# A change to a kernel

A Trainium2 kernel in raw Bass. Each change is traced through the code before it is run; then its result is given, and at the end why.

## The inputs

From the reference program:

~~~python
D_MODEL = 1024
BATCH = 1
SEQ = 128
DEPTH = 2
DEC_BATCH = 1
DEC_SEQ = 256
PAST_LEN = 128
GRID_W = 64
N_MIXERS = 2
N_DIFF = (DEPTH + 1) // 2
N_MLA = DEPTH // 2
N_MOD = 9
D_FF = 2816
DIFF_HEADS = 8
DIFF_HD = 64
DIFF_VD = 2 * DIFF_HD
MLA_HEADS = 16
MLA_NOPE = 64
MLA_ROPE = 32
MLA_QK = MLA_NOPE + MLA_ROPE
MLA_VD = 64
Q_RANK = 768
KV_RANK = 256
ROPE_THETA = 10000.0
EPS = 1e-6
Q_BLOCK = 128
DIFF_SCALE = DIFF_HD ** -0.5
MLA_SCALE = MLA_QK ** -0.5
kernel_name = "diffmla_macaron_adaln_prefix_step"
~~~

The reference program's inputs, by name, type and shape:

~~~text
x_prompt: float32 [1, 128, 1024]
x_sample: float32 [1, 256, 1024]
c: float32 [1, 1024]
cache_diff_k: float32 [1, 1, 128, 8, 2, 64]
cache_diff_v: float32 [1, 1, 128, 8, 128]
cache_mla_ckv: float32 [1, 1, 128, 256]
cache_mla_kpe: float32 [1, 1, 128, 32]
c_ctx: float32 [1024]
w_mod: float32 [2, 1024, 9216]
b_mod: float32 [2, 9216]
norm_g: float32 [2, 3, 1024]
ffn_w_in: float32 [2, 2, 1024, 5632]
ffn_w_out: float32 [2, 2, 2816, 1024]
diff_w_qkv: float32 [1, 1024, 3072]
diff_q_norm: float32 [1, 64]
diff_k_norm: float32 [1, 64]
diff_lambda: float32 [1, 4, 64]
diff_subln: float32 [1, 128]
diff_w_o: float32 [1, 1024, 1024]
mla_w_down: float32 [1, 1024, 1056]
mla_q_a_norm: float32 [1, 768]
mla_kv_a_norm: float32 [1, 256]
mla_w_q_up: float32 [1, 768, 1536]
mla_w_kv_up: float32 [1, 256, 2048]
mla_q_norm: float32 [1, 96]
mla_k_norm: float32 [1, 96]
mla_w_o: float32 [1, 1024, 1024]
~~~

## The kernel

This version passes the check below. Parts that the changes do not touch are left out, as marked.

~~~python
import math
from contextlib import ExitStack
import concourse.bass as bass
from concourse import mybir
import numpy as np
F32 = mybir.dt.float32
F32R = mybir.dt.float32r
ALU = mybir.AluOpType
ACT = mybir.ActivationFunctionType
AX = mybir.AxisListType
D = 1024
FF = 2816
P = 128
KD = D // P
KF = FF // P
T = 384
TX = T + 4
LAT = slice(0, 256)
CTX = slice(256, 384)
SEGS = ((0, CTX), (1, LAT))
NB = T // P
EPS = 1e-6
DEPTH = 2
DIFF_HEADS, DIFF_HD, DIFF_VD = 8, 64, 128
MLA_HEADS, NOPE, ROPE, MLA_VD = 16, 64, 32, 64
QK = NOPE + ROPE
# ... lines 27 to 35 left out
PHASE = {}
# ... lines 37 to 41 left out
SLOTS = 3
MODS = DEPTH * 9 * KD
FIRST_MODS = 2 * KD
WM_SLOTS = 5
# ... lines 46 to 49 left out
def mods_before(name, f, m):
    n = 0
    for g in range(4):
        for ph, count in (("in", KF), ("out", 2 * KD)):
            for j in range(count):
                if (ph, g, j) == (name, f, m):
                    return n
                n += mod_units(ph, g, j)
    return n
# ... lines 59 to 67 left out
def build_step(nc, d, o):
    ctx = ExitStack()
    with ctx:
        def sem(name):
            return ctx.enter_context(nc.semaphore(name))
        def sb(name, shape, dt=F32, where=ctx):
            return where.enter_context(nc.sbuf_tensor(name, shape, dt))
# ... lines 75 to 82 left out
        hf = sb("hf", [P, 4, T])
# ... lines 84 to 86 left out
        sqacc = sb("sqacc", [P, T])
# ... lines 88 to 91 left out
        modc = sb("modc", [P, DEPTH * 72, 2])
        bmod = sb("bmod", [P, DEPTH * 72, 2])
        norm_g = sb("norm_g", [P, 6, KD, 2])
        gmul = sb("gmul", [P, KD, 2])
        gres = sb("gres", [P, KD, 2])
        ones = sb("ones", [P, P])
        ident = sb("ident", [P, P])
# ... lines 99 to 110 left out
        gm = sb("gm", [P, 2, QK])
# ... lines 112 to 121 left out
        early = ExitStack()
        cond = sb("cond", [P, 2, D], where=early)
        ffn = ExitStack()
        wm = sb("wm", [P, WM_SLOTS, D], where=ffn)
# ... lines 126 to 132 stand in the diff
        with ExitStack() as part:
            sb("below_xg", [P, 3, T], where=part)
# ... lines 135 to 158 left out
        with ExitStack() as part:
# ... lines 160 to 180 left out
            with ExitStack() as part2:
# ... lines 182 to 185 left out
                with ExitStack() as part3:
                    me = sb("me", [P, 3, ROW], where=part3)
# ... lines 188 to 193 stand in the diff
        x_in = sem("x_in")
        params_in = sem("params_in")
# ... lines 196 to 198 left out
        y_done = sem("y_done")
        w_loaded = [sem(f"w_loaded{i}") for i in range(SLOTS)]
# ... lines 201 to 207 stand in the diff
        cond_ready = sem("cond_ready")
        out_ready = sem("out_ready")
        x_squared = sem("x_squared")
        x_done = sem("x_done")
        sq_added = sem("sq_added")
        mod_step = sem("mod_step")
        ss_ready = sem("ss_ready")
        var_ready = sem("var_ready")
        rstd_ready = sem("rstd_ready")
        bc_ready = sem("bc_ready")
        h_tmp = sem("h_tmp")
        h_lat = sem("h_lat")
        h_ctx = sem("h_ctx")
        h_hi_done = sem("h_hi_done")
        h_lo_done = sem("h_lo_done")
        gains = sem("gains")
        shift_ready = sem("shift_ready")
        xg_hi_done = sem("xg_hi_done")
        xg_lo_done = sem("xg_lo_done")
        xg_used = sem("xg_used")
        rb_ready = sem("rb_ready")
# ... lines 229 to 302 left out
            return arr[i] if name in ("in", "out", "wo") else arr
        norms = [("in", 0), ("qkv", 0), ("in", 1), ("in", 2), ("down", 0), ("in", 3)]
# ... lines 305 to 310 stand in the diff
            return KD * DEFER[n] + k + 1
        def temp(n, k):
            return hn[:, k % 3, :] if n in DEFER else hf[:, k % 4, :]
        def bank_pair(m):
            return (0, 4, 2)[m % 3]
        RES_BASE = {ph: KD * n for n, ph in enumerate(residuals)}
        C_BANK = (0, 1, 2, 6, 7, 3, 6, 7)
        def mdst(t):
            if t < 12:
                return mqT[:, 4 * (t // 3):4 * (t // 3) + 4, (t % 3) * P:(t % 3 + 1) * P]
            g, slot = divmod(t - 12, 4)
            return mkT[0:QK, 4 * g:4 * g + 4, slot * P:(slot + 1) * P]
        def ddst(t):
            if t < 6:
                return dqT[:, 4 * (t // 3):4 * (t // 3) + 4, (t % 3) * P:(t % 3 + 1) * P]
            g, slot = divmod(t - 6, 4)
# ... lines 327 to 334 left out
        def wm_loads(q):
            return 16 * (q // WM_SLOTS + 1)
        block = ctx.enter_context(nc.Block())
        @block.sync
        def _(sp):
            def load(n, name, i, at):
                slot, width = n % SLOTS, PHASE[name, i][2]
                if n >= SLOTS:
                    sp.wait_ge(panel_used, n - SLOTS + 1)
                sp.dma_start(w_raw[:, slot, 0:width], src_of(name, i)[at]).then_inc(w_loaded[slot], 16)
# ... lines 345 to 360 stand in the diff
                base = PHASE[name, i][0]
                if (name, i) == ("in", 1):
                    sp.wait_ge(out_done, 16)
                for m in range(count):
# ... lines 365 to 372 left out
            assert asked == MODS
            for k in range(0, KD, 2):
                sp.wait_ge(x_done, RES_BASE["out", 3] + k + 2)
                sp.dma_start(o["yT"][k:k + 2].rearrange("k p t -> p k t"), x[:, k:k + 2, :]).then_inc(y_done, 16)
# ... lines 377 to 382 stand in the diff
            nc.gpsimd.affine_select(out=ident[:], in_=ident[:], compare_op=ALU.not_equal, fill=1.0, base=0,
                                    pattern=[[-1, P]], channel_multiplier=1).then_inc(pool_consts, 1)
            def norm(n):
                pool.wait_ge(var_ready, n + 1)
                nc.gpsimd.tensor_tensor(rstd[:], var[:], nhalf[:, 0:NB], ALU.pow).then_inc(rstd_ready, 1)
# ... lines 388 to 418 left out
        def _(act):
            def high(n):
                name, i, width = PANEL[n]
                slot = n % SLOTS
                act.wait_ge(w_loaded[slot], 16 * (n // SLOTS + 1))
                if n >= SLOTS:
                    act.wait_ge(panel_used, n - SLOTS + 1)
                nc.scalar.activation(w_hi[:, slot, 0:width], w_raw[:, slot, 0:width], ACT.Copy).then_inc(w_hi_done, 1)
            def high_of(name, i, k):
                high(PHASE[name, i][0] + k)
            def latents(n, k, gm, shift):
                act.wait_ge(h_tmp, KD * n + k + 1)
                nc.scalar.activation(temp(n, k)[:, LAT], temp(n, k)[:, LAT], ACT.Identity, bias=shift,
                                     scale=gm).then_inc(h_lat, 1)
            def contexts(n, k, gm, shift):
                act.wait_ge(h_tmp, KD * n + k + 1)
                nc.scalar.activation(temp(n, k)[:, CTX], temp(n, k)[:, CTX], ACT.Identity, bias=shift,
                                     scale=gm).then_inc(h_ctx, 1)
            def h_high(n, k):
                act.wait_ge(h_lat, KD * n + k + 1)
                act.wait_ge(h_ctx, KD * n + k + 1)
                nc.scalar.activation(h_hi[:, k, :], temp(n, k), ACT.Copy).then_inc(h_hi_done, 1)
            def norm(n, layer, part):
                shift = 72 * layer + 24 * part
# ... lines 443 to 452 stand in the diff
                    ins = nc.scalar.activation(xg_of(n)[0][:, k, seg], x[:, k, seg], ACT.Copy, scale=gmul[:, k, s:s + 1])
                ins.then_inc(xg_hi_done, 1)
            def late_norm(f, n, layer, part):
                shift = 72 * layer + 24 * part
                base = PHASE["in", f][0]
                high(base + 2)
                act.wait_ge(bc_ready, n + 1)
# ... lines 460 to 473 stand in the diff
                    for s, seg in SEGS:
                        ins = nc.scalar.activation(sg[:, m, seg], sg[:, m, seg], ACT.Silu, bias=wshift[:, m, s:s + 1])
                    ins.then_inc(silu_done, 1)
                for m in range(2):
                    act.wait_ge(prod_ready, KF * f + m + 1)
                    nc.scalar.activation(g_hi[:, m, :], prod[:, m, :], ACT.Copy).then_inc(g_hi_done, 1)
# ... lines 480 to 486 stand in the diff
                for m in range(start, KF):
                    if m > 0:
                        high(base + m + 2)
                    act.wait_ge(panel_used, base + m + 1)
                    nc.scalar.activation(sg[:, m % 2, :], ps[:, bank_pair(m), 0:T], ACT.Silu).then_inc(silu_done, 1)
                    act.wait_ge(prod_ready, KF * f + m + 1)
                    nc.scalar.activation(g_hi[:, m, :], prod[:, m % 2, :], ACT.Copy).then_inc(g_hi_done, 1)
# ... lines 494 to 514 left out
            def diff():
# ... lines 516 to 526 left out
                for c in range(6):
# ... lines 528 to 539 left out
                    if c < 4:
# ... lines 541 to 544 left out
                        nc.scalar.activation(rms[:, 0:24], ssq[:, 0:24], ACT.Sqrt, bias=epsc[:, 0:1],
                                             scale=1.0 / DIFF_HD).then_inc(rms_done, 1)
# ... lines 547 to 584 left out
            def mla():
# ... lines 586 to 604 left out
                for c in range(4):
# ... lines 606 to 611 left out
                    nc.scalar.activation(rms[:, 0:12], ssq[:, 0:12], ACT.Sqrt, bias=epsc[:, 0:1],
                                         scale=1.0 / QK).then_inc(mrms_done, 1)
# ... lines 614 to 619 left out
                def values(half):
                    act.wait_ge(kv_values, half + 1)
                    for at, bank in ((0, 6), (2, 0)):
                        nc.scalar.activation(mv_all[:, at:at + 2, half * ROW:(half + 1) * ROW],
                                             ps[:, bank:bank + 2, :], ACT.Copy).then_inc(mv_done, 1)
                def key_squares(half):
# ... lines 626 to 628 left out
                    nc.scalar.activation(msq4, ps[:, 2:6, :], ACT.Square).then_inc(msq_done, 1)
                def key_roots(half):
                    act.wait_ge(mred_done, 5 + half)
                    nc.scalar.activation(rms[:, 0:32], ssq[:, 0:32], ACT.Sqrt, bias=epsc[:, 0:1],
                                         scale=1.0 / QK).then_inc(mrms_done, 1)
# ... lines 634 to 653 left out
                def evac_aT(u):
# ... lines 655 to 658 left out
                    nc.scalar.activation(maT[:, u % 2, 0:n], ps[:, 4 + u % 2, 0:n], ACT.Copy).then_inc(mat_done, 1)
# ... lines 660 to 663 left out
                for u in range(U):
                    evac_aT(u)
                    if u + 2 < U:
                        exps(u + 2)
                    if u == 1:
# ... lines 669 to 686 stand in the diff
            diff()
            wo(0, 2)
            late_norm(1, 2, 0, 2)
            ffn_in(1, 2)
            ffn_out(1, 3)
            late_norm(2, 3, 1, 0)
# ... lines 693 to 699 stand in the diff
            mla()
            wo(1, 5)
            late_norm(3, 5, 1, 2)
            ffn_in(3, 2)
            ffn_out(3)
        @block.vector
        def _(v):
            nc.vector.memset(epsc[:], EPS).then_inc(dve_consts, 1)
            nc.vector.memset(nhalf[:], -0.5).then_inc(dve_consts, 1)
            def low(n):
                width = PANEL[n][2]
                slot = n % SLOTS
                v.wait_ge(w_hi_done, n + 1)
                nc.vector.tensor_tensor(w_lo[:, slot, 0:width], w_raw[:, slot, 0:width],
                                        w_hi[:, slot, 0:width].bitcast(F32), ALU.subtract).then_inc(w_lo_done, 1)
            def low_of(name, i, k):
                low(PHASE[name, i][0] + k)
            def mod_half(q, s, panel, loaded, before):
                if s == 0:
                    v.wait_ge(*loaded)
                if before + s > 0:
                    v.wait_ge(mod_step, 2 * before + s - 1)
                nc.vector.scalar_tensor_tensor(mod_prod[:] if s == 0 else panel, panel, 1.0, cond[:, s, :],
                                               ALU.mult, ALU.mult,
                                               accum_out=modc[:, q, s:s + 1]).then_inc(mod_step, 1)
            mods = iter(range(2 * (MODS - FIRST_MODS)))
            def mod_units_now(n):
# ... lines 727 to 733 stand in the diff
                ins.then_inc(gains, 1)
                v.wait_ge(gains, gain_count[0])
            def one_plus_scale(layer, part, ks):
                scale = 72 * layer + 24 * part + 8
                gain(nc.vector.scalar_tensor_tensor(gmul[:, ks], modc[:, scale + ks.start:scale + ks.stop, :], 1.0,
# ... lines 739 to 751 stand in the diff
            def invert(n):
# ... lines 753 to 762 stand in the diff
                if k == 0:
                    v.wait_ge(bc_ready, n + 1)
                nc.vector.tensor_tensor(temp(n, k), x[:, k, :], ps[:, 6, 0:T], ALU.mult).then_inc(h_tmp, 1)
            def context(n, k, shift):
                v.wait_ge(h_tmp, KD * n + k + 1)
                nc.vector.tensor_scalar(hf[:, k % 4, CTX], hf[:, k % 4, CTX], gmul[:, k, 0:1],
                                        modc[:, shift + k, 0:1], ALU.mult, ALU.add).then_inc(h_ctx, 1)
            def h_low(n, k):
                v.wait_ge(h_hi_done, KD * n + k + 1)
# ... lines 772 to 801 stand in the diff
                        h_low(n, k - 1)
                    context(n, k, shift)
                    if k == 5:
                        low_of(*norms[n], 2)
                h_low(n, KD - 1)
            def shift_columns(n, layer, part):
                shift = 72 * layer + 24 * part
                hi, lo = xg_of(n)
                nc.vector.tensor_copy(hi[:, :, T:T + 2], modc[:, shift:shift + KD, :]).then_inc(shift_ready, 1)
                v.wait_ge(shift_ready, 2 * DEFER[n] + 1)
                nc.vector.tensor_tensor(lo[:, :, T:T + 2], modc[:, shift:shift + KD, :],
                                        hi[:, :, T:T + 2].bitcast(F32), ALU.subtract).then_inc(shift_ready, 1)
            def xg_low(n, k):
                hi, lo = xg_of(n)
                v.wait_ge(xg_hi_done, xg_val(n, k))
# ... lines 817 to 819 left out
                ins.then_inc(xg_lo_done, 1)
            def scale_out(f, n, m):
                bank = bank_pair(m)
                v.wait_ge(panel_used, PHASE["in", f][0] + m + 1)
                for half in range(2):
                    nc.vector.tensor_copy(wshift[:, m, 2 * half:2 * half + 2], ps[:, bank + half, T:T + 2])
                nc.vector.tensor_tensor(sg[:, m, :], ps[:, bank, 0:T], sqacc[:], ALU.mult)
# ... lines 827 to 843 stand in the diff
                        ins = nc.vector.scalar_tensor_tensor(prod[:, m, seg], prod[:, m, seg],
                                                             wshift[:, m, 2 + s:3 + s], sg[:, m, seg],
                                                             ALU.add, ALU.mult)
                    ins.then_inc(prod_ready, 1)
                for m in range(2):
                    v.wait_ge(g_hi_done, KF * f + m + 1)
# ... lines 850 to 858 stand in the diff
                    ins = nc.vector.scalar_tensor_tensor(x[:, k, seg], ps[:, bank, seg], gres[:, k, s:s + 1],
                                                         x[:, k, seg], ALU.mult, ALU.add)
                ins.then_inc(x_done, 1)
            def ffn_in(f, start=0):
                base = PHASE["in", f][0]
                for m in range(start, KF):
                    if m > 0:
                        low(base + m + 2)
                    units = mod_units("in", f, m)
                    mod_units_now(units // 2)
                    v.wait_ge(panel_used, base + m + 1)
                    v.wait_ge(silu_done, KF * f + m + 1)
                    if start and m < start + 2:
                        v.wait_ge(g_ready, KF * f + m - 1)
                    nc.vector.tensor_tensor(prod[:, m % 2, :], ps[:, bank_pair(m) + 1, 0:T], sg[:, m % 2, :],
                                            ALU.mult).then_inc(prod_ready, 1)
                    mod_units_now(units - units // 2)
                    v.wait_ge(g_hi_done, KF * f + m + 1)
                    nc.vector.tensor_tensor(g_lo[:, m, :], prod[:, m % 2, :], g_hi[:, m, :].bitcast(F32),
                                            ALU.subtract).then_inc(g_ready, 1)
            def ffn_out(f, layer, part, after, late=None):
                base, rb = PHASE["out", f][0], RES_BASE["out", f]
                for j in range(2 * KD):
# ... lines 882 to 894 left out
                    if j % 2:
                        v.wait_ge(panel_used, base + j + 1)
                        update(k, 6 + k % 2)
                    if base + j + 2 < PANELS and j < 2 * KD - 1:
                        low(base + j + 2)
                if after:
# ... lines 901 to 906 stand in the diff
                base, rb = PHASE["wo", l][0], RES_BASE["wo", l]
                residual_gains(l, 1, 1.0)
                norm_gains(*after)
                shift_columns(late, *after)
                for j in range(4):
                    for b in range(2):
# ... lines 913 to 919 left out
                        else:
                            v.wait_ge(panel_used, base + j + 1)
                        update(k, (2 if j % 2 else 4) + b)
                    if 0 < j < 3:
# ... lines 924 to 929 stand in the diff
                count[0] += 1
                ins.then_inc(dve, 1)
                v.wait_ge(dve, count[0])
# ... lines 933 to 946 left out
            def diff():
                for c in range(4):
# ... lines 949 to 952 left out
                    nc.vector.tensor_reduce(ssq[:, 0:24].rearrange("p (b g) -> p b g", b=NB),
                                            sq3[:].rearrange("p b (g e) -> p b g e", g=8), AX.X,
                                            ALU.add).then_inc(red_done, 1)
# ... lines 956 to 966 left out
                    v.wait_ge(dve, count[0])
# ... lines 968 to 1059 left out
            def mla():
# ... lines 1061 to 1174 left out
                def scale(u):
# ... lines 1176 to 1185 left out
                for u in range(U + 2):
# ... lines 1187 to 1194 left out
                    if u >= 5 and u % 4 == 1:
# ... lines 1196 to 1198 left out
                        nc.vector.tensor_copy(h_hi[:, pr, :], ps[:, bank, 0:T]).then_inc(mo_hi, 1)
                        v.wait_ge(mo_hi, pr + 1)
# ... lines 1201 to 1206 stand in the diff
            nc.vector.tensor_reduce(lams[:], lamt[:], AX.X, ALU.add).then_inc(lam_step, 1)
# ... lines 1208 to 1214 stand in the diff
            wo(0, (0, 2), 2)
            late_norm(1, 2, 0, 2)
            ffn_in(1, 2)
# ... lines 1218 to 1228 left out
        def _(pe):
            def mm3(out, l_hi, l_lo, r_hi, r_lo, first, last):
                nc.tensor.matmul(out, l_hi, r_hi, start=first, stop=False)
# ... lines 1232 to 1248 stand in the diff
                for b in range(NB):
                    mm = nc.tensor.matmul(ps[:, 6, b * P:(b + 1) * P], rstd[:, b:b + 1].to_broadcast([P, P]),
                                          ident[:], start=True, stop=True)
                mm.then_inc(bc_ready, 1)
            def norm(n):
                sum_squares(n)
                broadcast(n)
            def w_tile(slot, t, n=P):
                return w_hi[:, slot, t * n:(t + 1) * n], w_lo[:, slot, t * n:(t + 1) * n]
            def ffn_in(f, n):
# ... lines 1259 to 1264 left out
                def early(m, k):
                    hi, lo = xg_of(n)
                    for half in range(2):
                        mm = mm3(ps[:, bank_pair(m) + half, 0:T + 2], *w_tile((base + m) % SLOTS, KD * half + k),
                                 hi[:, k, 0:T + 2], lo[:, k, 0:T + 2], k == 0, k == KD - 1)
# ... lines 1270 to 1293 stand in the diff
                                pe.wait_ge(w_lo_done, base + m + 1)
# ... lines 1295 to 1300 stand in the diff
                        pe.wait_ge(scaled_out, 2 * DEFER[n] + m - 2)
                    elif m >= 3:
# ... lines 1303 to 1307 left out
                    mm.then_inc(panel_used, 1)
            def ffn_out(f):
                base = PHASE["out", f][0]
                rb = RES_BASE["out", f]
                kh = KF // 2
                for dc in range(KD):
                    if dc >= 2:
                        pe.wait_ge(x_done, rb + dc - 1)
                    for half in range(2):
# ... lines 1317 to 1323 left out
                        mm.then_inc(panel_used, 1)
            def wo(layer, parts, before=None):
                base = PHASE["wo", layer][0]
                rb = RES_BASE["wo", layer]
                for j in range(4):
                    n = base + j
                    pe.wait_ge(w_lo_done, n + 1)
                    if j >= 2:
                        pe.wait_ge(x_done, rb + 2 * (j - 2) + 2)
                    if j % 2 == 0:
# ... lines 1334 to 1341 left out
                        mm.then_inc(panel_used, 1)
# ... lines 1343 to 1358 left out
            def diff():
# ... lines 1360 to 1372 left out
                for t in range(14):
# ... lines 1374 to 1378 left out
                    for i in range(4):
                        if t < 6:
                            src = qn[:, t % 3, (4 * (t // 3) + i) * P:(4 * (t // 3) + i + 1) * P]
                        else:
                            g, slot = divmod(t - 6, 4)
# ... lines 1384 to 1406 left out
                def values(u):
                    h = u // 2
                    pe.wait_ge(at_done, u + 1)
                    if u >= 1:
                        pe.wait_ge(o_done, u)
                    for j, (qb, at, slots) in enumerate(pieces(u)):
                        for kb, slot in enumerate(slots):
                            mm = nc.tensor.matmul(ps[:, 7, j * P:(j + 1) * P],
                                                  aT[:, u % 2, at + kb * P:at + (kb + 1) * P],
                                                  v_all[:, slot, h * DIFF_VD:(h + 1) * DIFF_VD], start=kb == 0,
                                                  stop=kb == len(slots) - 1)
                    mm.then_inc(pv_ready, 1)
# ... lines 1419 to 1452 left out
            def mla():
# ... lines 1454 to 1510 left out
                def turns(ts):
                    for t in ts:
                        if t >= 2:
                            pe.wait_ge(*evacuated(t - 2))
                        for i in range(4):
# ... lines 1516 to 1518 left out
                            else:
                                g, slot = divmod(t - 12, 4)
# ... lines 1521 to 1566 left out
                def values(u):
                    h = u // 2
                    row = MLA_VD * (h % 2)
                    pe.wait_ge(mat_done, u + 1)
                    if u % 4 == 0 and u >= 8:
                        pe.wait_ge(mo_lo, u // 4 - 1)
                    for qb, at, slots in pieces(u):
                        for kb, slot in enumerate(slots):
                            mm = nc.tensor.matmul(ps[row:row + MLA_VD, 6 + (h // 2) % 2, qb * P:(qb + 1) * P],
                                                  mv_all[:, slot, h * MLA_VD:(h + 1) * MLA_VD],
                                                  maT[:, u % 2, at + kb * P:at + (kb + 1) * P], start=kb == 0,
                                                  stop=kb == len(slots) - 1)
                    mm.then_inc(mpv_ready, 1)
# ... lines 1580 to 1588 left out
                for u in range(U + 1):
                    if u + 3 < U:
                        scores(u + 3)
                    if u < U:
                        turn(u)
# ... lines 1594 to 1600 stand in the diff
            last_turns = diff()
            wo(0, oT_lo, last_turns)
            ffn_in(1, 2)
# ... lines 1604 to 1626 left out
def kernel(x_prompt, x_sample, c, cache_diff_k, cache_diff_v, cache_mla_ckv, cache_mla_kpe, c_ctx,
# ... lines 1628 to 1632 left out
    A = np.asarray
# ... lines 1634 to 1638 left out
    both = np.stack([A(diff_w_o)[0], A(mla_w_o)[0]])
    arrays = {
        "xT": tokens.reshape(T, KD, P).transpose(2, 1, 0),
# ... lines 1642 to 1648 stand in the diff
        "w_qkv": A(diff_w_qkv)[0].reshape(2, 4, P, 6, ROW).transpose(3, 0, 2, 1, 4).reshape(12, P, 4 * ROW),
        "w_o": both.reshape(2, KD, P, 4, 2, P).transpose(0, 3, 2, 4, 1, 5).reshape(2, 4, P, 16 * P),
        "w_down": A(mla_w_down)[0, :, :D].reshape(2, 4, P, 2, ROW).transpose(3, 0, 2, 1, 4).reshape(4, P, 4 * ROW),
# ... lines 1652 to 1677 left out
~~~

## The check

Each version is built for the chip and then run in the instruction-level simulator with its race detector on. The run must end, and the outputs must be finite and agree with the reference within bounds. A version can fail by a data race, a semaphore race, a deadlock, NaN or inf, wrong values, a read of memory that it has not written, or a refusal by the build. The simulator fills memory that was never written with NaN and refuses most reads of bytes that still belong to an earlier tile. The race detector takes semaphore waits and drains, with what follows from them, as order. Queue order serves between TensorE's matmuls and transposes, except in the row-tile case below; on another engine it does not order a compute instruction's write after an earlier compute instruction's read, whatever the distance. It also counts as data races, when nothing orders them, two engines on one PSUM bank and 32-partition quadrant, reads included; two matmuls from different row tiles of one tiling mode into one bank and quadrant; and two Pool instructions in which different Q7 cores both read or both write the same 16 partitions, the cores being counted from each operand's start partition. A wait on an engine's compute instruction covers its earlier compute instructions. Most reads of SBUF or PSUM bytes last written under another tensor's name are refused, padding included.

## Change 1, to the kernel above

~~~diff
--- before.py
+++ after.py
@@ -126,7 +126,7 @@
         mod_prod = sb("mod_prod", [P, D], where=ffn)
         hn = sb("hn", [P, 3, T], where=ffn)
         with ExitStack() as part:
-            wm_first = sb("wm_first", [P, FIRST_MODS, D], where=part)
+            wm_first = sb("wm_first", [P, KD, KD, 2 * P], where=part)
         with ExitStack() as part:
             g_hi = sb("g_hi", [P, KF, T], F32R, part)
             g_lo = sb("g_lo", [P, KF, T], F32R, part)
@@ -188,6 +188,10 @@
                     ma = sb("ma", [P, 2, ROW], where=part3)
                     maT = sb("maT", [P, 2, ROW], where=part3)
         squares_all = wm[:].rearrange("p a b -> p (a b)")[:, 0:KD * T].rearrange("p (k t) -> p k t", k=KD)
+        rowm = mod_prod[:, 0:512].rearrange("p (b o) -> p b o", b=2)
+        condT = mod_prod[:, 512:768].rearrange("p (k c) -> p k c", k=KD)
+        cond_raw = mod_prod[:, 768:784].rearrange("p (k c) -> p k c", k=KD)
+        pick = mod_prod[:, 784:786]
         ps = ctx.enter_context(nc.psum_tensor("ps", [P, 8, ROW], F32))
         small_in = sem("small_in")
         cond_in = sem("cond_in")
@@ -201,7 +205,14 @@
         w_hi_done = sem("w_hi_done")
         w_lo_done = sem("w_lo_done")
         panel_used = sem("panel_used")
-        wmf_loaded = [sem(f"wmf_loaded{i}") for i in range(FIRST_MODS)]
+        wmf_loaded = [sem(f"wmf_loaded{i}") for i in range(KD)]
+        condT_in = sem("condT_in")
+        condT_zero = sem("condT_zero")
+        condT_ready = sem("condT_ready")
+        pick_ready = sem("pick_ready")
+        rows_ready = sem("rows_ready")
+        rows_copied = sem("rows_copied")
+        first_mods = sem("first_mods")
         wm_loaded = [sem(f"wm_loaded{i}") for i in range(WM_SLOTS)]
         pool_consts = sem("pool_consts")
         dve_consts = sem("dve_consts")
@@ -305,6 +316,11 @@
         ffns = [("in", i) for i in range(4)]
         residuals = [("out", 0), ("wo", 0), ("out", 1), ("out", 2), ("wo", 1), ("out", 3)]
         DEFER = {2: 0, 3: 1, 5: 2}
+        ROOT_COPY = {0: 1, 2: 2, 3: 3, 5: 4}
+        def first_bank(k):
+            return 6 if k % 2 else 2
+        def rows_bank(k):
+            return 3 if k % 2 else 7
         def xg_of(n):
             return (hx_hi, hx_lo) if n == 3 else (xg_hi, xg_lo)
         def xg_val(n, k):
@@ -345,16 +361,16 @@
             def load_mod(q):
                 j = q - FIRST_MODS
                 if j >= WM_SLOTS:
-                    sp.wait_ge(mod_step, 2 * (q - WM_SLOTS + 1))
-                sp.dma_start(wm[:, j % WM_SLOTS, :], d["w_mod"][q]).then_inc(wm_loaded[j % WM_SLOTS], 16)
+                    sp.wait_ge(mod_step, 2 * (j - WM_SLOTS + 1))
+                sp.dma_start(wm[:, j % WM_SLOTS, :], d["w_mod"][j]).then_inc(wm_loaded[j % WM_SLOTS], 16)
+            sp.dma_start(cond_raw, d["condT"]).then_inc(condT_in, 16)
+            sp.dma_start(x[:], d["xT"]).then_inc(x_in, 16)
+            for k in range(KD):
+                sp.dma_start(wm_first[:, k], d["w_mod_first"][k]).then_inc(wmf_loaded[k], 16)
+                if k < 2:
+                    load(k, "in", 0, k)
+            load(2, "in", 0, 2)
             sp.dma_start(cond[:], d["cond"]).then_inc(cond_in, 16)
-            for k in range(KD):
-                for q in (KD + k, k):
-                    sp.dma_start(wm_first[:, q, :], d["w_mod"][q]).then_inc(wmf_loaded[q], 16)
-                if k == 0:
-                    sp.dma_start(x[:], d["xT"]).then_inc(x_in, 16)
-                if 2 <= k < 2 + SLOTS:
-                    load(k - 2, "in", 0, k - 2)
             sp.wait_ge(ss_ready, 1)
             asked = FIRST_MODS
             for name, i, count, width in _ORDER:
@@ -377,6 +393,7 @@
             sp.wait_ge(y_done, 16 * (KD // 2))
         @block.gpsimd
         def _(pool):
+            nc.gpsimd.memset(condT, 0.0).then_inc(condT_zero, 1)
             nc.gpsimd.memset(ident[:], 0.0).then_inc(pool_consts, 1)
             nc.gpsimd.memset(ones[:], 1.0).then_inc(pool_consts, 1)
             pool.wait_ge(pool_consts, 2)
@@ -443,10 +460,34 @@
                 for k in range(KD):
                     latents(n, k, gmul[:, k, 1:2], modc[:, shift + k, 1:2])
                     h_high(n, k)
-                    if n == 0 and k < SLOTS:
+                    if k == 4:
+                        high_of(*norms[n], 2)
+            def first_norm():
+                act.wait_ge(condT_in, 16)
+                act.wait_ge(condT_zero, 1)
+                nc.scalar.activation(condT[:, :, 0:2], cond_raw, ACT.Silu).then_inc(condT_ready, 1)
+                act.wait_ge(x_in, 16)
+                for k in range(KD):
+                    nc.scalar.activation(squares_all[:, k, :], x[:, k, :], ACT.Square).then_inc(x_squared, 1)
+                def normed(k):
+                    latents(0, k, gmul[:, k, 1:2], modc[:, k, 1:2])
+                    contexts(0, k, gmul[:, k, 0:1], modc[:, k, 0:1])
+                    h_high(0, k)
+                for k in range(KD):
+                    act.wait_ge(rows_ready, k + 1)
+                    if k >= 2:
+                        act.wait_ge(first_mods, k - 1)
+                    nc.scalar.activation(rowm[:, k % 2, :], ps[:, rows_bank(k), 0:2 * P],
+                                         ACT.Copy).then_inc(rows_copied, 1)
+                    if k == 1:
+                        act.wait_ge(bc_ready, 1)
+                        nc.scalar.activation(sqacc[:], ps[:, 6, 0:T], ACT.Copy).then_inc(rb_ready, 1)
+                    if k >= 1:
+                        normed(k - 1)
+                    if k < 2:
                         high(k)
-                    elif n > 0 and k == 4:
-                        high_of(*norms[n], 2)
+                normed(KD - 1)
+                high(2)
             def xg_high(n, k):
                 act.wait_ge(shift_ready, 2 * DEFER[n] + 1)
                 for s, seg in SEGS:
@@ -460,14 +501,15 @@
                 nc.scalar.activation(sqacc[:], ps[:, 6, 0:T], ACT.Copy).then_inc(rb_ready, 1)
                 for k in range(KD):
                     latents(n, k, gmul[:, k, 1:2], modc[:, shift + k, 1:2])
-                    contexts(n, k, gmul[:, k, 0:1], modc[:, shift + k, 0:1])
+                    if k % 2 == 0:
+                        contexts(n, k, gmul[:, k, 0:1], modc[:, shift + k, 0:1])
                     if n == 3:
                         if k < KD - 1:
                             act.wait_ge(xg_used, k + 1)
                         else:
                             act.wait_ge(panel_used, base + 2)
                     h_high(n, k)
-                    if k == 5:
+                    if k == 4:
                         high(base + 3)
                 for m in range(2):
                     act.wait_ge(scaled_out, 2 * DEFER[n] + m + 1)
@@ -480,7 +522,7 @@
             def squares(rb, k):
                 act.wait_ge(x_done, rb + k + 1)
                 if k > 1:
-                    act.wait_ge(sq_added, (rb // KD) * (KD - 1) + k - 1)
+                    act.wait_ge(sq_added, (rb // KD + 1) * (KD - 1) + k - 1)
                 nc.scalar.activation(square[:] if k else sqacc[:], x[:, k, :], ACT.Square).then_inc(x_squared, 1)
             def ffn_in(f, start=0):
                 base = PHASE["in", f][0]
@@ -669,18 +711,16 @@
                         high_of("wo", 1, 2)
             for dst, name in ((bmod, "b_mod"), (norm_g, "norm_g")):
                 act.dma_start(dst[:], d[name]).then_inc(small_in, 16)
+            first_norm()
+            act.wait_ge(cond_in, 16)
+            nc.scalar.activation(cond[:], cond[:], ACT.Silu).then_inc(cond_ready, 1)
             for dst, name in ((ropes, "ropes"), (gq, "gq"), (gm, "gm"), (subg, "subg"), (gdown, "gdown"),
                               (lamp, "lamp"), (kpw, "kpw")):
                 act.dma_start(dst[:], d[name]).then_inc(params_in, 16)
-            act.wait_ge(cond_in, 16)
-            nc.scalar.activation(cond[:], cond[:], ACT.Silu).then_inc(cond_ready, 1)
-            act.wait_ge(x_in, 16)
-            nc.scalar.activation(squares_all, x[:], ACT.Square).then_inc(x_squared, 1)
-            norm(0, 0, 0)
             ffn_in(0)
             ffn_out(0)
             act.wait_ge(panel_used, PHASE["qkv", 0][0])
-            act.wait_ge(mod_step, 2 * FIRST_MODS + mods_before("in", 1, 0))
+            act.wait_ge(mod_step, mods_before("in", 1, 0))
             act.dma_start(kn[:, 0, :], d["cache_k"]).then_inc(diff_in, 16)
             act.dma_start(v_all[:, 0, :], d["cache_v"]).then_inc(diff_in, 16)
             norm(1, 0, 1)
@@ -693,7 +733,7 @@
             ffn_in(2, 2)
             ffn_out(2)
             act.wait_ge(panel_used, PHASE["down", 0][0])
-            act.wait_ge(mod_step, 2 * MODS)
+            act.wait_ge(mod_step, 2 * (MODS - FIRST_MODS))
             act.dma_start(cck[:], d["cache_ckv"]).then_inc(mla_in, 16)
             act.dma_start(kpe[:, 0, :], d["cache_kpe"]).then_inc(mla_in, 16)
             norm(4, 1, 1)
@@ -727,7 +767,7 @@
                 for _ in range(n):
                     j, s = divmod(next(mods), 2)
                     slot = j % WM_SLOTS
-                    mod_half(FIRST_MODS + j, s, wm[:, slot, :], (wm_loaded[slot], wm_loads(j)), FIRST_MODS + j)
+                    mod_half(FIRST_MODS + j, s, wm[:, slot, :], (wm_loaded[slot], wm_loads(j)), j)
             gain_count = [0]
             def gain(ins):
                 gain_count[0] += 1
@@ -739,13 +779,13 @@
                                                     norm_g[:, 3 * layer + part, ks], ALU.add, ALU.mult))
             def norm_gains(layer, part):
                 shift = 72 * layer + 24 * part
-                v.wait_ge(mod_step, 2 * (shift + 16))
+                v.wait_ge(mod_step, 2 * (shift + 16 - FIRST_MODS))
                 gain(nc.vector.tensor_tensor(modc[:, shift:shift + 16, :], modc[:, shift:shift + 16, :],
                                              bmod[:, shift:shift + 16, :], ALU.add))
                 one_plus_scale(layer, part, slice(0, KD))
             def residual_gains(layer, part, factor):
                 gate = 72 * layer + 24 * part + 16
-                v.wait_ge(mod_step, 2 * (gate + 8))
+                v.wait_ge(mod_step, 2 * (gate + 8 - FIRST_MODS))
                 gain(nc.vector.tensor_tensor(modc[:, gate:gate + 8, :], modc[:, gate:gate + 8, :],
                                              bmod[:, gate:gate + 8, :], ALU.add))
                 gain(nc.vector.tensor_scalar(gres[:], modc[:, gate:gate + 8, :], factor, None, ALU.mult))
@@ -753,10 +793,10 @@
                 v.wait_ge(ss_ready, n + 1)
                 nc.vector.tensor_scalar(var[:], ps[:, 6, T:T + NB], 1.0 / D, EPS, ALU.mult, ALU.add).then_inc(var_ready, 1)
             def scaled(n, k):
-                if n in DEFER:
+                if n in ROOT_COPY:
                     if k == 0:
-                        v.wait_ge(rb_ready, DEFER[n] + 1)
-                    elif k >= 3:
+                        v.wait_ge(rb_ready, ROOT_COPY[n])
+                    elif n and k >= 3:
                         v.wait_ge(h_lo_done, h_val(n, k - 3))
                     nc.vector.tensor_tensor(temp(n, k), x[:, k, :], sqacc[:], ALU.mult).then_inc(h_tmp, 1)
                     return
@@ -772,30 +812,32 @@
                 nc.vector.tensor_tensor(h_lo[:, k, :], temp(n, k), h_hi[:, k, :].bitcast(F32),
                                         ALU.subtract).then_inc(h_lo_done, 1)
             def first_norm():
-                v.wait_ge(cond_ready, 1)
+                v.wait_ge(pool_consts, 3)
+                nc.vector.tensor_reduce(pick, ident[:].rearrange("p (g c) -> p c g", g=4)[:, 0:2, :], AX.X,
+                                        ALU.add).then_inc(pick_ready, 1)
+                for k in range(1, KD):
+                    v.wait_ge(x_squared, k + 1)
+                    if k > 1:
+                        v.wait_ge(sq_added, k - 1)
+                    nc.vector.tensor_tensor(sqacc[:], squares_all[:, 0, :] if k == 1 else sqacc[:],
+                                            squares_all[:, k, :], ALU.add).then_inc(sq_added, 1)
                 v.wait_ge(small_in, 32)
-                after = {2: (0,), 3: (1, 2, 3), 4: (4,), 5: (5,), 6: (6,), 7: (7,)}
+                invert(0)
                 for k in range(KD):
-                    for s, q in enumerate((KD + k, k)):
-                        for c in range(2):
-                            mod_half(q, c, wm_first[:, q, :], (wmf_loaded[q], 16), 2 * k + s)
-                    v.wait_ge(mod_step, 4 * k + 4)
-                    for q in (KD + k, k):
-                        gain(nc.vector.tensor_tensor(modc[:, q, :], modc[:, q, :], bmod[:, q, :], ALU.add))
+                    v.wait_ge(first_mods, k + 1)
+                    gain(nc.vector.tensor_tensor(modc[:, k:k + KD + 1:KD, :],
+                                                 ps[:, first_bank(k), 0:4].rearrange("p (s c) -> p s c", s=2),
+                                                 bmod[:, k:k + KD + 1:KD, :], ALU.add))
                     one_plus_scale(0, 0, slice(k, k + 1))
-                    if k == 1:
-                        invert(0)
-                    for kk in after.get(k, ()):
-                        scaled(0, kk)
-                        if kk:
-                            h_low(0, kk - 1)
-                        context(0, kk, 0)
-                    if 3 <= k < 3 + SLOTS:
-                        low(k - 3)
+                    scaled(0, k)
+                    if k:
+                        h_low(0, k - 1)
+                    if k < 2:
+                        low(k)
                 h_low(0, KD - 1)
+                low(2)
             def norm(n, layer, part):
                 shift = 72 * layer + 24 * part
-                invert(n)
                 for k in range(KD):
                     scaled(n, k)
                     if k:
@@ -827,17 +869,21 @@
                 nc.vector.tensor_tensor(prod[:, m, :], ps[:, bank + 1, 0:T], sqacc[:], ALU.mult).then_inc(scaled_out, 1)
             def late_norm(f, n, layer, part):
                 base = PHASE["in", f][0]
-                low(base + 2)
-                invert(n)
+                shift = 72 * layer + 24 * part
                 for k in range(KD):
                     scaled(n, k)
+                    if k % 2:
+                        context(n, k, shift)
                     if k:
                         h_low(n, k - 1)
-                    if k == 3:
+                    if k == 1:
+                        low(base + 2)
+                    elif k == 3:
                         scale_out(f, n, 0)
+                    elif k == 6:
+                        low(base + 3)
                 h_low(n, KD - 1)
                 scale_out(f, n, 1)
-                low(base + 3)
                 for m in range(2):
                     v.wait_ge(silu_done, KF * f + m + 1)
                     for s, seg in SEGS:
@@ -850,9 +896,9 @@
                     nc.vector.tensor_tensor(g_lo[:, m, :], prod[:, m, :], g_hi[:, m, :].bitcast(F32),
                                             ALU.subtract).then_inc(g_ready, 1)
             def add_square(rb, k):
-                v.wait_ge(x_squared, 1 + rb + k + 1)
+                v.wait_ge(x_squared, KD + rb + k + 1)
                 if k > 1:
-                    v.wait_ge(sq_added, (rb // KD) * (KD - 1) + k - 1)
+                    v.wait_ge(sq_added, (rb // KD + 1) * (KD - 1) + k - 1)
                 nc.vector.tensor_tensor(sqacc[:], sqacc[:], square[:], ALU.add).then_inc(sq_added, 1)
             def update(k, bank):
                 for s, seg in SEGS:
@@ -901,6 +947,8 @@
                     add_square(rb, KD - 1)
                 if late:
                     xg_low(late, KD - 1)
+                if after:
+                    invert(rb // KD + 1)
                 if base + 2 * KD + 1 < PANELS:
                     low(base + 2 * KD + 1)
             def wo(l, after, late):
@@ -924,6 +972,7 @@
                         low(base + j + 2)
                 add_square(rb, KD - 1)
                 xg_low(late, KD - 1)
+                invert(late)
                 low(base + 5)
             count = [0]
             def step(ins):
@@ -1201,6 +1250,8 @@
                         nc.vector.tensor_tensor(h_lo[:, pr, :], ps[:, bank, 0:T],
                                                 h_hi[:, pr, :].bitcast(F32), ALU.subtract).then_inc(mo_lo, 1)
             first_norm()
+            v.wait_ge(cond_ready, 1)
+            ffn_in(0)
             v.wait_ge(params_in, 112)
             nc.vector.tensor_tensor(lamt[:], lamp[:, 0::2, :], lamp[:, 1::2, :], ALU.mult).then_inc(lam_step, 1)
             v.wait_ge(lam_step, 1)
@@ -1208,7 +1259,6 @@
             nc.vector.tensor_copy(kpw_hi[:], kpw[:]).then_inc(kpw_done, 1)
             v.wait_ge(kpw_done, 1)
             nc.vector.tensor_tensor(kpw_lo[:], kpw[:], kpw_hi[:].bitcast(F32), ALU.subtract).then_inc(kpw_done, 1)
-            ffn_in(0)
             ffn_out(0, 0, 0, (0, 1))
             norm(1, 0, 1)
             diff()
@@ -1232,17 +1282,10 @@
                 nc.tensor.matmul(out, l_hi, r_lo, start=False, stop=False)
                 return nc.tensor.matmul(out, l_lo, r_hi, start=False, stop=last)
             def sum_squares(n):
-                if n == 0:
-                    pe.wait_ge(x_squared, 1)
-                    for b in range(NB):
-                        for k in range(KD):
-                            mm = nc.tensor.matmul(ps[:, 6, T + b:T + b + 1], squares_all[:, k, b * P:(b + 1) * P],
-                                                  ones[:, 0:1], start=k == 0, stop=k == KD - 1)
-                else:
-                    pe.wait_ge(sq_added, (KD - 1) * n)
-                    for b in range(NB):
-                        mm = nc.tensor.matmul(ps[:, 6, T + b:T + b + 1], sqacc[:, b * P:(b + 1) * P], ones[:, 0:1],
-                                              start=True, stop=True)
+                pe.wait_ge(sq_added, (KD - 1) * (n + 1))
+                for b in range(NB):
+                    mm = nc.tensor.matmul(ps[:, 6, T + b:T + b + 1], sqacc[:, b * P:(b + 1) * P], ones[:, 0:1],
+                                          start=True, stop=True)
                 mm.then_inc(ss_ready, 1)
             def broadcast(n):
                 pe.wait_ge(rstd_ready, n + 1)
@@ -1270,24 +1313,42 @@
                     return mm
                 if n in DEFER:
                     pe.wait_ge(w_lo_done, base + 1)
-                    for k in range(KD - 1):
-                        if k == KD - 2:
+                    for k in range(KD):
+                        pe.wait_ge(xg_lo_done, xg_val(n, k))
+                        mm = early(0, k)
+                        if k == 2:
                             sum_squares(n)
-                        pe.wait_ge(xg_lo_done, xg_val(n, k))
-                        early(0, k)
+                        elif k == 4:
+                            broadcast(n)
+                    mm.then_inc(panel_used, 1)
                     pe.wait_ge(w_lo_done, base + 2)
                     for k in range(KD):
                         mm = early(1, k)
                         if k < KD - 1 and n == 3:
                             mm.then_inc(xg_used, 1)
-                        if k == 0:
-                            broadcast(n)
-                        elif k == 1:
-                            pe.wait_ge(xg_lo_done, xg_val(n, KD - 1))
-                            early(0, KD - 1).then_inc(panel_used, 1)
                     mm.then_inc(panel_used, 1)
                 else:
-                    for k in range(KD):
+                    def mod_rows(k):
+                        pe.wait_ge(wmf_loaded[k], 16)
+                        if k >= 2:
+                            pe.wait_ge(rows_copied, k - 1)
+                        for i in range(2):
+                            for g in range(4):
+                                mm = nc.tensor.matmul(ps[32 * g:32 * g + 32, rows_bank(k), 0:2 * P],
+                                                      condT[:, 4 * i + g, :], wm_first[:, k, 4 * i + g, :],
+                                                      start=i == 0, stop=i == 1)
+                        mm.then_inc(rows_ready, 1)
+                    def mod_columns(k):
+                        pe.wait_ge(rows_copied, k + 1)
+                        if k == 1:
+                            pe.wait_ge(rb_ready, ROOT_COPY[0])
+                        elif k >= 2:
+                            pe.wait_ge(h_tmp, k - 1)
+                        for s in range(2):
+                            mm = nc.tensor.matmul(ps[:, first_bank(k), 2 * s:2 * s + 2],
+                                                  rowm[:, k % 2, s * P:(s + 1) * P], pick, start=True, stop=True)
+                        mm.then_inc(first_mods, 1)
+                    def both(k):
                         pe.wait_ge(h_lo_done, h_val(n, k))
                         for m in range(2):
                             if k == 0:
@@ -1295,6 +1356,19 @@
                             mm = part(m, k)
                             if k == KD - 1:
                                 mm.then_inc(panel_used, 1)
+                    pe.wait_ge(condT_ready, 1)
+                    pe.wait_ge(pick_ready, 1)
+                    for k in range(KD):
+                        mod_rows(k)
+                        if k == 0:
+                            sum_squares(0)
+                        elif k == 1:
+                            broadcast(0)
+                        else:
+                            both(k - 2)
+                        mod_columns(k)
+                    both(KD - 2)
+                    both(KD - 1)
                 for m in range(2, KF):
                     pe.wait_ge(w_lo_done, base + m + 1)
                     if n in DEFER and m in (3, 4):
@@ -1594,7 +1668,6 @@
                     if u >= 1:
                         values(u - 1)
             pe.wait_ge(pool_consts, 3)
-            norm(0)
             ffn_in(0, 0)
             ffn_out(0)
             norm(1)
@@ -1642,7 +1715,9 @@
         "cond": every(np.stack([A(c_ctx), A(c)[0]]), 2, D),
         "b_mod": np.broadcast_to(A(b_mod).reshape(DEPTH * 72, P).T[:, :, None], (P, DEPTH * 72, 2)),
         "norm_g": np.broadcast_to(A(norm_g).reshape(6, KD, P).transpose(2, 0, 1)[..., None], (P, 6, KD, 2)),
-        "w_mod": A(w_mod).reshape(DEPTH, D, 72, P).transpose(0, 2, 3, 1).reshape(MODS, P, D),
+        "condT": np.stack([A(c_ctx).reshape(D), A(c)[0].reshape(D)]).reshape(2, KD, P).transpose(2, 1, 0),
+        "w_mod_first": A(w_mod)[0][:, 0:2 * D].reshape(KD, P, 2, KD, P).transpose(3, 1, 0, 2, 4).reshape(KD, P, KD, 2 * P),
+        "w_mod": A(w_mod).reshape(DEPTH, D, 72, P).transpose(0, 2, 3, 1).reshape(MODS, P, D)[FIRST_MODS:],
         "w_in": A(ffn_w_in).reshape(4, KD, P, 2, KF, P).transpose(0, 4, 2, 3, 1, 5).reshape(4, KF, P, 16 * P),
         "w_out": A(ffn_w_out).reshape(4, 2, KF // 2, P, KD, P).transpose(0, 4, 1, 3, 2, 5)
                   .reshape(4, 2 * KD, P, 11 * P),
~~~

### Trace

1. Hunks in order.
 - `wm_first` is reshaped to `[P, KD, KD, 2 * P]`.
 - `rowm`, `condT`, `cond_raw` and `pick` become views of `mod_prod`.
 - `wmf_loaded` shrinks to 8, and seven semaphores are new.
 - `ROOT_COPY`, `first_bank` (2/6) and `rows_bank` (7/3) are new.
 - SP loads are reordered, and `load_mod` counts by j.
 - Pool zeroes `condT`.
 - ACT gets `first_norm`. Its `late_norm` calls `contexts` only for even k, and `sq_added` and `mod_step` counts shift.
 - DVE has a new `first_norm`, `invert` moves into `ffn_out` and `wo`, and `late_norm` calls `context` for odd k.
 - PE gets `mod_rows` and `mod_columns`; the early panels are reordered.
 - Host arrays gain `condT` and `w_mod_first`, and `w_mod` is cut.

2. Space. Old `wm_first` is 16*1024*4 = 65536 bytes a partition; new is 8*8*256*4 = 65536. The views lie in `mod_prod` at 0:512, 512:768, 768:784 and 784:786, disjoint and within 1024. Closed.

3. Algebra of the first modulations. `condT[:, 4 * i + g, :]` has 32 columns, two real and 30 zeroed by Pool (`condT_zero` is awaited by ACT before the Silu). Four outputs at partitions 0, 32, 64 and 96 fill all 128 rows of the bank, so `ps[:, rows_bank(k), 0:2 * P]` is fully written. With g inside i, each quadrant starts once and accumulates once; the Trainium skill's PSUM page clears bits per bank and quadrant, so one group's start does not clear another's. All use K=128, so row tiles do not differ, and the TensorE page allows column tiles at 0/32/64/96. `pick[p,c]` sums `ident[p, 32g+c]`, which is 1 where p%32 = c, so the column matmul adds the four partial rows. `modc[:, k:k + KD + 1:KD, :]` names k and k+8, matching s = shift, scale. The host transpose (3,1,0,2,4) gives k, p, kd, s, o. Right.

4. Does the first norm deadlock? PE: `mod_rows(0)`, `sum_squares(0)` (needs `sq_added` 7, fed by eight ACT squares), `mod_columns(0)` (`rows_copied` 1), `mod_rows(1)`, `broadcast(0)`, `mod_columns(1)` (`rb_ready` 1, set by ACT at k=1 after `bc_ready`). At k=2, `both(0)` needs `h_lo_done` 1 from DVE trip 1, which needs `first_mods` 2, already given, and `h_hi_done` 1 from ACT's `normed(0)`. `low(0)` and `low(1)` follow `high(0)` and `high(1)` in trips 0 and 1. At k=7, `both(5)` needs DVE trip 6. Then `both(6)` uses trip 7 and `both(7)` the `h_low` after the loop. No cycle.

5. Bank reuse there. `mod_rows(2)` rewrites bank 7 after `rows_copied` 1. `mod_columns(2)` rewrites bank 2 after `h_tmp` 1, which follows DVE's read of it. Bank 6: `mod_columns(1)` waits for ACT's copy of the broadcast, while DVE's read of columns T.. is ordered by `var_ready`, `rstd_ready` and `broadcast`. `rowm` slot reuse waits on `first_mods, k - 1`. Closed.

6. `mod_prod` is later overwritten by `mod_half` in DVE's `ffn_in(0)`. DVE has by then waited `first_mods` 8, which covers every PE read of `condT`, `rowm` and `pick`. `wm` loads follow `ss_ready` 1, after the DVE reads of `squares_all`. `mod_step` counts shift by 2*16 = 32 consistently. Closed.

7. Counts of squares. `x_squared` starts with 8, and `add_square` waits `KD + rb + k + 1`. `sq_added` has 7 before residual 0; both waits use `(rb // KD + 1) * 7`, and `sum_squares(n)` waits 7(n+1). Agree.

8. Moved `invert`. `ffn_out` calls `invert(rb // KD + 1)`: rb 0 gives 1, 16 gives 3, 24 gives 4; `wo` gives 2 and 5. Each norm is inverted once. PE reaches `sum_squares(n)` at k=2 of the early panel with xg and the panel's low part already issued by DVE, so DVE's wait on `ss_ready` is met. Closed.

9. `late_norm`, n=2, first trips. ACT: `latents(2,0)`, `contexts(2,0)` ending `.then_inc(h_ctx, 1)`, then `h_high(2,0)` with `act.wait_ge(h_ctx, KD * n + k + 1)`, which is 17. DVE: `scaled(2,0)`, `scaled(2,1)`, then `context(2,1)`, also ending `.then_inc(h_ctx, 1)`. Norms 0 and 1 leave `h_ctx` at 16. Question: can DVE's increment for k=1 arrive before ACT's for k=0?

10. What holds DVE's `context(2,1)` back? Its wait is `h_tmp` 18, set by DVE itself. `scaled(2,1)` waits on `h_lo_done` only for k >= 3, and `h_low(n, 0)` comes after `context`. So nothing orders it after ACT's `contexts(2,0)`. Two engines increment `h_ctx` unordered, and the wait for 17 can be met by either. If DVE's comes first, `h_high(2,0)` may read `hn[:, 0, CTX]` while `contexts(2,0)` is still writing; the ScalarE queue being FIFO does not mean that the write is complete when the read starts, and the pages give no visibility guarantee from it.

11. Do later trips repair it? At k=3 `scaled(2,3)` waits `h_lo_done` of k=0, which follows `h_high(2,0)` but not `contexts(2,2)`. So `h_high(2,2)`, waiting for 19, can be met by DVE's `context(2,3)`. The last pair, 6 and 7, has the same shape: `scaled(2,7)` waits for `h_lo_done` of 4. n=3 and n=5 repeat it. In the passing code all of a norm's `h_ctx` increments come from one engine (ACT in `late_norm`, DVE in `norm`); the new `first_norm` keeps to ACT alone. The mix is new in `late_norm`.

12. Operand of the same call. `context` writes `hf[:, k % 4, CTX]`, but for n in `DEFER`, `temp(n, k)` is `hn[:, k % 3, :]`. So for odd k the context columns of `hn` never receive `gmul` and the shift, while `hf` (held in `ctx`, finite from norm 1) is rescaled to no purpose. `h_high(2,1)` therefore takes plain x times rstd for tokens 256 to 383. That gives wrong values in the context part of three FFNs for most panels, but shows only when outputs are compared.

13. Remaining places. `late_norm`'s `low(base + 2)` at k=1 follows ACT's first `high`; `low(base + 3)` at k=6 follows ACT's `high` at k=4, which needs `panel_used` base+1, given by PE without DVE's `late_norm`. For n=3 the `xg_used` increments on `early(1, k)` now follow all of `early(0)`, so overwriting `hx` remains guarded. Parameter loads moved later are still awaited by `params_in` 112.

14. Weighing. Two faults are certain from the printed code: the shared `h_ctx` count with unordered increments from ACT and DVE, and the wrong buffer in `context`. The first is met during the run, at the first late norm, and the race detector is on. The second would be visible only at the output comparison. A data race on `hn` is the consequence of the same count, but the ambiguous wait is the cause. The forecast is a semaphore race, with wrong values the next most likely outcome.

Verdict before the run: it fails with a semaphore race (chance of passing: 3 in 100).

### Result

The version failed with a semaphore race.

~~~text
SemaphoreRace: Activation (I-1470) waits for semaphore $148 h_ctx >= 17, which can be met by Activation (I-1467) (incremented it to 17) and also by DVE (I-3925) (incremented it to 18): on hardware the wait may pass after either.
~~~

## Trying a fix

Steps 9 to 11 found it: Activation I-1467 is `contexts(2, 0)`, DVE I-3925 is `context(2, 1)`, and I-1470's wait for 17 belongs to `h_high(2, 0)`. The odd columns need their own count, and `context` must write `temp(n, k)`, step 12's fault.

~~~diff
--- before.py
+++ after.py
@@ -230,4 +230,5 @@
         h_lat = sem("h_lat")
         h_ctx = sem("h_ctx")
+        h_odd = sem("h_odd")
         h_hi_done = sem("h_hi_done")
         h_lo_done = sem("h_lo_done")
@@ -318,4 +319,11 @@
         DEFER = {2: 0, 3: 1, 5: 2}
         ROOT_COPY = {0: 1, 2: 2, 3: 3, 5: 4}
+        def context_wait(n, k):
+            odd = (KD // 2) * sum(j < n for j in DEFER)
+            if n not in DEFER:
+                return h_ctx, KD * n - odd + k + 1
+            if k % 2:
+                return h_odd, odd + k // 2 + 1
+            return h_ctx, KD * n - odd + k // 2 + 1
         def first_bank(k):
             return 6 if k % 2 else 2
@@ -454,5 +462,5 @@
             def h_high(n, k):
                 act.wait_ge(h_lat, KD * n + k + 1)
-                act.wait_ge(h_ctx, KD * n + k + 1)
+                act.wait_ge(*context_wait(n, k))
                 nc.scalar.activation(h_hi[:, k, :], temp(n, k), ACT.Copy).then_inc(h_hi_done, 1)
             def norm(n, layer, part):
@@ -806,6 +814,7 @@
             def context(n, k, shift):
                 v.wait_ge(h_tmp, KD * n + k + 1)
-                nc.vector.tensor_scalar(hf[:, k % 4, CTX], hf[:, k % 4, CTX], gmul[:, k, 0:1],
-                                        modc[:, shift + k, 0:1], ALU.mult, ALU.add).then_inc(h_ctx, 1)
+                nc.vector.tensor_scalar(temp(n, k)[:, CTX], temp(n, k)[:, CTX], gmul[:, k, 0:1],
+                                        modc[:, shift + k, 0:1], ALU.mult,
+                                        ALU.add).then_inc(h_odd if n in DEFER else h_ctx, 1)
             def h_low(n, k):
                 v.wait_ge(h_hi_done, KD * n + k + 1)
~~~

Only DVE increments `h_odd`. On `h_ctx` the norms add 8, 8, 4, 4, 8, 4, so norms 2 to 5 start from 16, 20, 24 and 32, as `context_wait` computes, and a change of engine between norms is ordered by `h_high`. The semaphore total returns to the passing version's. The risk is a left-out use of `h_ctx`, or another fault in the rebuilt first norm that this message hid; neither is visible in the printed lines. Chance of passing: 83 in 100.

The patched version passed the check.

The run confirms that the check finds no fault in the patched version, which was not run on a chip. The patch cures both faults: each late wait has one possible source, and DVE scales the `hn` column that `h_high` reads. It adds no further order and gives up no part of the split. No run tested the `temp(n, k)` hunk alone, so its need rests on the code.

## Why change 1 failed

The message's rule decides the case: a wait for a count races when an increment that it was not meant to count can help to meet it, being ordered neither after the wait nor after the increments that it counts. Before the change ACT made every `h_ctx` increment of a late norm, one `contexts` call for each k, so each count had one source. In `norm` DVE alone made them.

The second fault falls under another rule: a helper has to address the buffer that its caller's path uses. `context` was sound while only norms outside `DEFER` called it, since `temp(n, k)` is `hf` there.

On a chip the wait could pass early, leaving `h_high` directly behind `contexts` on ACT. The Trainium skill measured stale same-engine reads on VectorE, and on ScalarE only for an accumulator output used as a scale, so harm from this race alone is unclear.

The trace in hindsight. Steps 9 and 10 decided it: 8 + 8 = 16, the wait for 17, and no wait holding `context(2, 1)` behind `contexts(2, 0)`. Step 8's "at k=2 of the early panel" is too broad: it holds for the deferred norms 2, 3 and 5, while PE's `norm(1)` calls `sum_squares` directly.

The result confirms the first pair; the later pairs of step 11 were not reported on their own. Step 12 holds by the code. Step 8's "`wo` gives 2 and 5" rests for 5 on ACT's printed `wo(1, 5)`, as DVE's own call is left out.

To carry over. When a loop's work that fed one counting semaphore is split between two engines, check for each wait value that only the increments that it is meant to count can meet it, or count each engine on its own semaphore. Check also that a helper borrowed from another path addresses the buffer that this path uses.
